# A change to a kernel

A Trainium2 kernel in raw Bass. Each change is traced through the code before it is run; then its result is given, and at the end why.

## The inputs

From the reference program:

~~~python
D_MODEL = 2048
BATCH = 1
SEQ = 256
DEPTH = 1
EPS = 1e-6
N_BRANCH = 3
BRANCH_WIDTH = D_MODEL // 4
SGU_GROUPS = 8
SGU_GROUP_DIM = BRANCH_WIDTH // SGU_GROUPS
SGU_CHUNK = 128
MOBA_HEADS = 8
MOBA_HEAD_DIM = BRANCH_WIDTH // MOBA_HEADS
MOBA_BLOCK = 256
MOBA_TOPK = 3
MOBA_QBLOCK = 64
POOL_WINDOWS = (2, 4, 8, 16)
POOL_GROUPS = 4
POOL_GROUP_DIM = BRANCH_WIDTH // POOL_GROUPS
IN_SPLIT_POINTS = tuple(BRANCH_WIDTH * i for i in range(1, 7))
IN_WIDTH = 6 * BRANCH_WIDTH + N_BRANCH * D_MODEL
D_FF = 11 * D_MODEL // 4
CONV_WIDTH = 3
N_MOD = 6
_first_inputs = first_inputs
_narrow_inputs = first_inputs
N_META = 16
MLA_HEADS = 16
Q_LORA = 512
KV_LORA = 512
QK_NOPE = 128
QK_ROPE = 64
V_HEAD = 128
ROPE_THETA = 10000.0
Q_BLOCK = 128
SSM_WIDTH = 1024
SSM_GROUP = 16
SSM_GROUPS = SSM_WIDTH // SSM_GROUP
SSM_STATE = 64
DT_MIN = 1e-3
DT_MAX = 1e-1
N_BRANCH_2 = 2
D_FF_2 = -(-8 * D_MODEL // (3 * 256)) * 256
OFF_Q = Q_LORA
OFF_KV = OFF_Q + KV_LORA
def setup_inputs(seed=0):
    out = dict(first_inputs(seed))
    for name, value in second_inputs(seed + 1).items():
        if name != "x":
            out[name + "_2"] = value
    return out
def setup_inputs(seed=0):
    import zlib
    import numpy as np
    out = dict(_drawn_inputs(seed))
    spreads = {}
    factors = {'meta_tokens_2': 8.0,
     'norm_mix_2': 8.0,
     'w_in_2': 4.114,
     'norm_q_2': 8.0,
     'w_q_up_2': 8.0,
     'norm_kv_2': 8.0,
     'w_kv_up_2': 7.282,
     'w_attn_proj_2': 7.275,
     'ssm_lambda_re_2': 64.0,
     'ssm_lambda_im_2': 64.0,
     'ssm_log_step_2': 64.0,
     'ssm_b_re_2': 64.0,
     'ssm_b_im_2': 64.0,
     'ssm_c_re_2': 64.0,
     'ssm_c_im_2': 64.0,
     'ssm_d_2': 5.05,
     'w_glu_val_2': 4.436,
     'w_glu_gate_2': 8.0,
     'w_out_2': 3.797,
     'norm_ffn_2': 64.0,
     'norm_final_2': 7.662}
    for name, (base, spread) in spreads.items():
        noise = np.random.default_rng([zlib.crc32(name.encode()), seed]).standard_normal(out[name].shape)
        drawn = base * np.exp(spread * noise) if base else spread * noise
        out[name] = __import__('jax').numpy.asarray(drawn.astype(out[name].dtype))
    for name, factor in factors.items():
        out[name] = (out[name] * factor).astype(out[name].dtype)
    return out
~~~

## The kernel

This version passes the check below. Parts that the changes do not touch are left out, as marked.

~~~python
from contextlib import ExitStack, contextmanager
import numpy as np
import concourse.bass as bass
from concourse import mybir
F32 = mybir.dt.float32
F32R = mybir.dt.float32r
ALU = mybir.AluOpType
ACT = mybir.ActivationFunctionType
AX = mybir.AxisListType
P = 128
D = 2048
KD = D // P
S = 256
TT = S // P
# ... lines 15 to 17 left out
C = 512
GK = 4
BW = 512
NMOD = 6
FF = 5632
KF = FF // P
FC = FF // 256
# ... lines 25 to 44 left out
CH_DOWN2 = CH_DOWN1 + 4 + 4 + 8 + 4 + 8 + 4 + FC
CH_OUT2 = CH_DOWN2 - FC - 4
# ... lines 47 to 55 stand in the diff
DOWN_TILES = [4] * 8 + [3] * 4
G_IN1, G_MERGE, G_OUT1, G_UP, G_DOWN = 72, 12, 16, 88, 48
G_IN2, G_HEADS, G_PROJ, G_GLU, G_OUT2 = 48, 16, 16, 16, 16
N_GROUPS = G_IN1 + G_MERGE + G_OUT1 + G_UP + G_DOWN + G_IN2 + G_HEADS + G_PROJ + G_GLU + G_OUT2 + G_UP + G_DOWN
# ... lines 60 to 65 stand in the diff
    @property
    def n(self):
        if self.i is None:
            return self.base + self.k
        return self.i * self.per + (self.base + self.k)
    @property
    def slot(self):
        return self.base + self.k
    def on_bank(self, b):
        if self.i is None:
            return (self.base + self.k + 1 - b) // 2
        return self.i * (self.per // 2) + (self.base + self.k + 1 - b) // 2
    def early(self, n):
        return self.i is None and self.base + self.k < n
    def add(self, n=1):
        self.k += n
@contextmanager
def engine_loop(eng, times, *tallies):
    with eng.Fori(0, times) as i:
        for t, per in tallies:
            t.base, t.k, t.i, t.per = t.base + t.k, 0, i, per
        yield i
        for t, per in tallies:
            assert t.k == per, [(a.k, b) for a, b in tallies]
    for t, per in tallies:
        t.base, t.k, t.i = t.base + per * times, 0, None
class Chain:
    def __init__(self, eng, sem):
        self.eng, self.sem, self.t = eng, sem, Tally()
# ... lines 95 to 98 left out
def block_program(nc, a, out):
    with ExitStack() as ctx:
# ... lines 101 to 107 left out
        def sem(name):
            if name not in sems:
                sems[name] = ctx.enter_context(nc.semaphore(name))
            return sems[name]
        raw = at("w_raw", [P, 4, GK, C], 0)
# ... lines 113 to 122 left out
        wconv = small("conv_taps", [P, FC, 4, 4])
        mcol = small("mod_cols", [P, (NMOD - 2) * D // P])
        ones = small("ones", [P, 1])
        cond = small("cond", [P, KD])
        ssq = small("sumsq", [P, 8])
        rstd = small("rstd", [P, 8])
# ... lines 129 to 138 left out
        def u(name, shape, kb, dt=F32):
            return at(name, shape, U + kb, dt)
        ada1 = [u(f"ada1_{j}", [P, GK, C], 104 + 8 * j) for j in range(2)]
# ... lines 142 to 146 left out
        modr3 = u("mod_rows3", [D // P, P], 75.5)
        X0 = 64 - U
        h1T = [u("h1T_hi", [P, KD, S], 0, F32R), u("h1T_lo", [P, KD, S], 16, F32R)]
# ... lines 150 to 158 stand in the diff
        yp = u("pool_y", [P, 4, S], 88)
        sgug = u("sgu_g", [P, BW], 92)
# ... lines 161 to 240 left out
        tp = [ctx.enter_context(nc.psum_tensor(f"tp{i}", [P, C], F32)) for i in range(2)]
        ms = [ctx.enter_context(nc.psum_tensor(f"ms{i}", [P, C], F32)) for i in range(2)]
        block = ctx.enter_context(nc.Block())
# ... lines 244 to 249 stand in the diff
        tp_full, tp_hi = sem("tp_full"), sem("tp_hi")
        tp_free = [sem("tp_free0"), sem("tp_free1")]
        vt = brow[:].rearrange("p a b -> p (a b)")[:, 0:8 * NCH].rearrange("p (r q c) -> p r q c", r=2, q=4)
        sqj = brow[:, 0]
        gcol, gmix = mcol[:, 0:KD], mcol[:, KD:2 * KD]
# ... lines 255 to 262 stand in the diff
        def bank(n):
            return acc[n % 2]
        @block.sync
        def _(sp):
            def load(slot, src):
# ... lines 268 to 293 stand in the diff
                    sp.dma_start(a["g1_dram"][n], gs1[n % 2][:]).then_inc(g1_saved[n % 2], 16)
            for s in range(G_MERGE):
                sp.wait_ge(pe_used, G_IN1 + s + 1)
# ... lines 297 to 303 left out
            for s in range(G_OUT1):
                g_ = G_IN1 + G_MERGE + s
                sp.wait_ge(pe_used, g_ + 1)
                load(s % 4, a["w_stream"][g_ + 4])
                if s + 2 < A_OUT:
                    sp.wait_ge(mod_used, A_IN + s + 1)
                    load_ada(ada2, s % 2, a["ada_stream"][N_FRONT + A_IN + s + 2])
            def stream(g0, g1):
                with sp.Fori(0, (g1 - g0) // 4) as i:
                    for j in range(4):
                        sp.wait_ge(pe_used, i * 4 + (g0 + j + 1))
                        load(j, row(a["w_stream"], i * 4 + (g0 + j + 4)))
            def one(g_):
                sp.wait_ge(pe_used, g_ + 1)
# ... lines 318 to 385 left out
        def _(pool):
# ... lines 387 to 389 left out
            def fetch(name, dst, src):
                pool.dma_start(dst, src).then_inc(sem("ld_" + name), 16)
            def bc(row):
                return row.partition_broadcast(P)
            def rsqrt_mean(width, parts):
                pool.wait_ge(sem("ssq"), norms.n + 1)
# ... lines 396 to 400 left out
                pool.sem_inc(sem("rstd"), 1)
            chain(g.memset(mhalf[:], -0.5))
# ... lines 403 to 411 stand in the diff
            fetch("small", ssmd[:], a["ssm_d"])
            fetch("tril", tril[:], a["tril"])
            rsqrt_mean(D, [(P, 0, 2)])
            def bias_row(n):
# ... lines 416 to 422 stand in the diff
            fetch("pool_c", poolm[:], a["pool_m"])
# ... lines 424 to 435 left out
            def save_mod(count, src, n0, n1):
                pool.wait_ge(sem("mod_rows"), count)
                pool.dma_start(a["mod_dram"][n0:n1].rearrange("a (b p) -> (a b) p", p=P), src).then_inc(sem("mod_saved"), 16)
            def gate_back(i):
# ... lines 440 to 444 left out
                else:
# ... lines 446 to 452 stand in the diff
            pool.wait_ge(sem("y3_lo"), 4)
            fetch("x", x[:], a["x"].rearrange("(t p) d -> p t d", p=P))
            def rsqrt_chunks(so_far):
# ... lines 456 to 464 left out
                pool.sem_inc(sem("rstd"), 1)
# ... lines 466 to 469 left out
            def roots(so_far, sums, n):
# ... lines 471 to 473 left out
                def root(o, src):
                    chain(g.tensor_scalar(o, src, 1.0 / D, EPS, ALU.mult, ALU.add))
                    chain(g.tensor_tensor(o, o, mhalf[:, 0:2], ALU.pow))
                    pool.sem_inc(sem("rstd"), 1)
# ... lines 478 to 483 left out
                pool.wait_ge(sem("sums"), 4 * n - 2)
                add(r2, sums[:, :, 0], sums[:, :, 1])
                for c in (2, 3):
                    pool.wait_ge(sem("sums"), 4 * n - 3 + c)
# ... lines 488 to 491 left out
            pool.wait_ge(sem("mod_rows"), 1)
# ... lines 493 to 501 left out
            pool.wait_ge(sem("ssq"), norms.n + 1)
# ... lines 503 to 509 left out
            pool.sem_inc(sem("rstd"), 1)
# ... lines 511 to 657 left out
            for n in range(8):
                if n >= 2:
                    pool.wait_ge(sem("g_used"), n - 1)
                if n == 4:
                    pool.wait_ge(pe_used, G_BEFORE_HEADS + G_HEADS + G_PROJ)
# ... lines 663 to 665 left out
            pool.wait_ge(pe_used, N_GROUPS - G_DOWN)
# ... lines 667 to 669 left out
        def _(act):
            chain = Chain(act, sem("act_chain"))
            m, rounds, his = Tally(), Tally(), Tally()
            sc = nc.scalar
# ... lines 674 to 680 stand in the diff
                act.wait_ge(tp_full, rounds.n + 1)
                sc.activation(dst, tp[rounds.slot % 2][:, 0:w], ACT.Copy).then_inc(tp_hi, 1)
                rounds.add()
            def turns_hi(dst, n):
                for k in range(n // 2):
                    turn_hi(dst[:, 2 * k:2 * k + 2, :].rearrange("p a b -> p (a b)"))
            def squares(src, junk, where, cs, more=False):
                for k, c in enumerate(cs):
                    ins = sc.activation(junk(k), src(k), ACT.Square, accum_out=ssq[:where, c:c + 1])
                    if k < len(cs) - 1 or more:
                        chain(ins)
                return ins
# ... lines 693 to 702 stand in the diff
                    if m.n >= 4 * BRANCH + 6 and m.n % 4 == 2 and m.n < 4 * (BRANCH + 12) + 6:
                        gate((m.n - 6) // 4 - BRANCH)
            def gate(n):
                act.wait_ge(acc_free, BRANCH + n + 1)
# ... lines 707 to 712 left out
            def copy_round(r, dst, w):
                act.wait_ge(tp_full, r + 1)
                sc.activation(dst, tp[r % 2][:, 0:w], ACT.Copy).then_inc(tp_free[r % 2], 1)
            def hi_round(r, dst):
                act.wait_ge(tp_full, r + 1)
                sc.activation(dst, tp[r % 2][:], ACT.Copy).then_inc(tp_hi, 1)
            def pool_out(r):
                act.wait_ge(sem("pool_y"), r + 1)
                for q in range(2):
                    k = 2 * r + q
# ... lines 723 to 745 stand in the diff
                act.wait_ge(sem("max"), units.n + 1)
                s, f = units.slot % 2, units.slot % 4
                sc.activation(sct[:, s, 0:w], sct[:, s, 0:w], ACT.Exp, bias=nmax[:, f:f + 1],
                              accum_out=rsum[:, f:f + 1]).then_inc(sem("exp"), 1)
                units.add()
            def qk_copy(hp):
                r = R1[f"qk{hp}"]
                act.wait_ge(tp_full, r + 1)
                q = qkT[:, hp % 2].rearrange("p a b -> p (a b)")
                sc.activation(q[:, 0:S], tp[r % 2][:, 0:S], ACT.Copy, scale=SCALE1)
                sc.activation(q[:, S:2 * S], tp[r % 2][:, S:2 * S], ACT.Copy).then_inc(tp_free[r % 2], 1)
            for hp in range(4):
                b = 4 * BRANCH + 10 * hp
                to(b + 2)
                qk_copy(hp)
# ... lines 761 to 778 stand in the diff
                to(G_IN1 + 3 * n + 6)
# ... lines 780 to 789 left out
            def bank_squares(n, ready):
                act.wait_ge(pe_used, ready)
# ... lines 792 to 794 left out
            def x_squares(sums, n, new):
# ... lines 796 to 798 left out
                act.sem_inc(sem("sums"), 1)
            def normed(y, n, new, root):
                act.wait_ge(sem("x_new"), new)
                act.wait_ge(sem("rstd"), root)
# ... lines 803 to 805 left out
            def hi_mod(n):
                for k in range(2 * n, 2 * n + 2):
                    act.wait_ge(tp_full, rounds.n + 1)
                    for q in range(2):
                        kk = 2 * k + q
                        ins = sc.activation(h2T[0][:, kk], tp[rounds.slot % 2][:, q * S:(q + 1) * S], ACT.Identity,
                                            scale=scol2[:, 0, kk:kk + 1], bias=mcol[:, KD + kk:KD + kk + 1])
                    ins.then_inc(tp_hi, 1)
                    rounds.add()
            def hi_gain(dst, col, n, off=0):
                for k in range(2 * n, 2 * n + 2):
                    act.wait_ge(tp_full, rounds.n + 1)
                    for q in range(2):
                        kk = 2 * k + q
                        ins = sc.activation(dst[:, kk, off:off + S], tp[rounds.slot % 2][:, q * S:(q + 1) * S], ACT.Copy,
                                            scale=col[:, kk:kk + 1])
# ... lines 822 to 832 left out
            act.wait_ge(sem("mod_cols"), 3)
# ... lines 834 to 845 left out
            def up1(c, last=False):
# ... lines 847 to 849 left out
                for f in range(4):
                    ins = sc.activation(zc[:, f], bank(upc.slot)[:].rearrange("p a (b s) -> p (a b) s", s=S)[:, f],
                                        ACT.Identity, scale=wconv[:, bass.ds(c, 1), f, 2:3].rearrange("p a b -> p (a b)"),
                                        bias=wconv[:, bass.ds(c, 1), f, 3:4].rearrange("p a b -> p (a b)"))
# ... lines 854 to 888 left out
                        act.sem_inc(sem("ssq"), 1)
# ... lines 890 to 913 left out
            squares(lambda k: qlat[:, k], lambda k: latsq[:], P, (0, 1)).then_inc(sem("ssq"), 1)
            act.wait_ge(sem("lat"), 2)
            act.wait_ge(sem("ssq"), SSQ_LAT)
            squares(lambda k: kvlat[:, k], lambda k: latsq[:], P, (3, 4), True)
            squares(lambda k: kvlat[:META, 2], lambda k: latsq[:META, :], META, (5,)).then_inc(sem("ssq"), 1)
# ... lines 919 to 1069 left out
            act.wait_ge(sem("rstd"), NORMS_X3 + 1)
            sc.activation(fin[:, 1], fin[:, 1], ACT.Copy, scale=rstd[:, 1:2]).then_inc(sem("fin1"), 1)
        @block.vector
        def _(dve):
            chain = Chain(dve, sem("dve_chain"))
            m, chunks, rounds, los, norms = Tally(), Tally(), Tally(), Tally(), Tally()
            v = nc.vector
            def split():
                s = m.slot
                dve.wait_ge(hi_made, m.n + 1)
                v.tensor_tensor(wlo[:, s % 4], raw[:, s % 4], whi[:, s % 4].bitcast(F32), ALU.subtract).then_inc(lo_made, 1)
                m.add()
            def finish(n=4):
                for _ in range(n):
                    split()
                dve.wait_ge(pe_used, m.n - 2)
# ... lines 1086 to 1088 left out
            def turn_lo(lo, hi, w=2 * S):
                dve.wait_ge(tp_hi, los.n + 1)
                v.tensor_tensor(lo, tp[rounds.slot % 2][:, 0:w], hi.bitcast(F32), ALU.subtract).then_inc(tp_free[rounds.slot % 2], 1)
                los.add()
                rounds.add()
            def turns_lo(dst, n):
                for k in range(n // 2):
                    lo, hi = (d[:, 2 * k:2 * k + 2, :].rearrange("p a b -> p (a b)") for d in (dst[1], dst[0]))
                    turn_lo(lo, hi)
            def turn_copy(parts):
                dve.wait_ge(tp_full, rounds.n + 1)
# ... lines 1100 to 1102 left out
                ins.then_inc(tp_free[rounds.slot % 2], 1)
                rounds.add()
            def turned():
                for b in range(2):
                    dve.wait_ge(tp_free[b], rounds.on_bank(b))
            def rstd_wait():
                dve.wait_ge(sem("rstd"), norms.n + 1)
# ... lines 1110 to 1134 stand in the diff
                dve.wait_ge(ada_in[b], (adas.on_bank(b) + 1) * 16)
                for q in range(GK):
                    k = g * GK + q
# ... lines 1138 to 1141 left out
                dve.sem_inc(mod_used, 1)
                if g == GK - 1:
                    dve.sem_inc(mod_acc, 1)
# ... lines 1145 to 1151 stand in the diff
                o = pg[:, c] if n < 0 else gs1[n % 2][:]
# ... lines 1153 to 1163 stand in the diff
                dve.wait_ge(tp_full, r + 1)
                chain(v.tensor_tensor(mcol[:, 4 * j:4 * j + 4], mcol[:, 4 * j:4 * j + 4], tp[r % 2][:, 0:4], ALU.add))
                dve.sem_inc(tp_free[r % 2], 1)
            def lo_round(r, lo, hi):
                dve.wait_ge(tp_hi, los.n + 1)
                v.tensor_tensor(lo, tp[r % 2][:], hi.bitcast(F32), ALU.subtract).then_inc(tp_free[r % 2], 1)
                los.add()
            def mod_bias(c0, c1, total):
                dve.wait_ge(mod_sum, total)
                v.tensor_tensor(mcol[:, c0:c1], mcol[:, c0:c1], ms[0][:, 0:c1 - c0], ALU.add).then_inc(sem("mod_cols"), 1)
            def pooled(r):
                dve.wait_ge(sem("pooled"), r + 1)
                v.tensor_copy(pooledT[:, 2 * r:2 * r + 2].rearrange("p a b -> p (a b)"), ms[0][:]).then_inc(sem("pooledT"), 1)
            def pool_lo(r):
# ... lines 1178 to 1184 stand in the diff
            dve.wait_ge(sem("p_act"), 1)
            for t in range(TT):
                chain(v.reduce_sum(ssq[:, 6 + t:7 + t], pg[:, V_, t], AX.X))
# ... lines 1188 to 1201 stand in the diff
                o = pg[:, V_, t].rearrange("p (g d) -> p g d", g=8)
                chain(v.tensor_tensor(o, ms[t][:].rearrange("p (g d) -> p g d", g=8),
# ... lines 1204 to 1220 stand in the diff
                s, f = units.slot % 2, units.slot % 4
                chain(v.scalar_tensor_tensor(sct[:, s, 0:w], a_, scale, b_, ALU.mult, ALU.add))
# ... lines 1223 to 1225 left out
            def pair_lo(hp):
                dve.wait_ge(sem("y3_hi"), hp + 1)
                v.tensor_tensor(y3T[1][:, 1, hp], ms[1][:, 0:S], y3T[0][:, 1, hp].bitcast(F32), ALU.subtract).then_inc(sem("y3_lo"), 1)
            slopes = [2.0 ** (-(8.0 / HEADS1) * (h + 1)) for h in range(HEADS1)]
            dve.wait_ge(sem("ld_dist"), 16)
            for hp in range(4):
                b = 4 * BRANCH + 10 * hp
                for n in range(4):
# ... lines 1234 to 1241 stand in the diff
                        pair_lo(hp - 1)
                    to(b + 5 + 2 * n)
                    f = u_ % 4
# ... lines 1245 to 1255 stand in the diff
                f = outs.slot % 4
                dve.wait_ge(sem("exp"), 16 + outs.n + 1)
# ... lines 1258 to 1264 left out
            for i in range(G_MERGE):
# ... lines 1266 to 1269 left out
                dve.wait_ge(pe_used, G_IN1 + i + 1)
# ... lines 1271 to 1296 left out
            def lo_mod(n):
                for k in range(2 * n, 2 * n + 2):
                    dve.wait_ge(tp_hi, los.n + 1)
                    for q in range(2):
                        kk = 2 * k + q
# ... lines 1302 to 1308 left out
            def lo_gain(lo, hi, col, n, off=0):
                for k in range(2 * n, 2 * n + 2):
                    dve.wait_ge(tp_hi, los.n + 1)
                    for q in range(2):
                        kk = 2 * k + q
# ... lines 1314 to 1334 left out
                        dve.wait_ge(sem("mod_cols"), 2)
                        dve.wait_ge(sem("ld_cols"), 16)
                        v.scalar_tensor_tensor(scol2[:, 0], mcol[:, 2 * KD:3 * KD], 1.0, scol2[:, 1], ALU.add, ALU.mult).then_inc(sem("mod_cols"), 1)
# ... lines 1338 to 1393 left out
            dve.sem_inc(sem("mod_rows"), 1)
# ... lines 1395 to 1405 left out
                        dve.wait_ge(sem("rstd"), R_META)
# ... lines 1407 to 1489 left out
            lr, li, stp, mag, phi, kk, sn, cs, t9, t10 = (scol[:, j] for j in (0, 1, 3, 4, 5, 6, 7, 8, 9, 10))
# ... lines 1491 to 1588 left out
            def scale(j, n):
# ... lines 1590 to 1721 left out
        def _(pe):
            m, chunks, rounds = Tally(), Tally(), Tally()
            mm, tr = nc.tensor.matmul, nc.tensor.transpose
# ... lines 1725 to 1773 left out
            def turn(blocks):
                if not rounds.early(2):
                    pe.wait_ge(tp_free[rounds.slot % 2], rounds.on_bank(rounds.slot % 2))
                t = tp[rounds.slot % 2]
                for src, c in blocks:
                    n = src.shape[0]
                    w = int(np.prod(src.shape[1:]))
                    ins = tr(t[0:w, c:c + n], src, ident[0:n, 0:n])
                ins.then_inc(tp_full, 1)
                rounds.add()
            def turns(src, n):
                for k in range(n // 2):
                    turn([(src[:, t, (2 * k + q) * P:(2 * k + q + 1) * P], q * S + t * P) for q in range(2) for t in range(TT)])
            def turned():
# ... lines 1788 to 1815 stand in the diff
                    for q in range(GK):
                        k = g * GK + q
# ... lines 1818 to 1823 stand in the diff
                    if g == 0:
                        begin_chunk()
                    rows_group(bank(chunks.slot - 1), h1T, g)
            def copied(r):
                pe.wait_ge(tp_free[r % 2], r // 2 + 1)
            def ring(name):
                r = rounds.n
                assert R1[name] == r, (name, r)
                pe.wait_ge(tp_free[r % 2], rounds.on_bank(r % 2))
                return tp[r % 2]
            def product(j):
                t = ring(f"mod{j}")
                pe.wait_ge(mod_acc, sums.n + 1)
                for f in range(4):
                    ins = mm(t[:, f:f + 1], macc1[j % 2][:, f * P:(f + 1) * P], ones[:], start=True, stop=True)
                ins.then_inc(tp_full, 1)
                rounds.add()
                sums.add()
            def mod_product(macc, col):
                pe.wait_ge(mod_acc, sums.n + 1)
# ... lines 1844 to 1855 left out
            def pool_y(r):
# ... lines 1857 to 1859 left out
                for q in range(2):
# ... lines 1861 to 1874 stand in the diff
            for t in range(TT):
# ... lines 1876 to 1900 stand in the diff
                turn([(pg[:, Q_ + w_, t, hp * P:(hp + 1) * P], (2 * w_ + t) * P) for w_ in range(2) for t in range(TT)])
            def scores1(hp, n):
                h, qt = divmod(n, 2)
# ... lines 1904 to 1930 left out
            for hp in range(4):
# ... lines 1932 to 1935 left out
                qk_turn(hp)
# ... lines 1937 to 1967 stand in the diff
                pe.wait_ge(sem("merged"), n + 1)
                for k in range(2 * n, 2 * n + 2):
                    turn([(merged[:, t, (2 * k + q) * P:(2 * k + q + 1) * P], q * S + t * P) for q in range(2) for t in range(TT)])
# ... lines 1971 to 2020 left out
            pe.wait_ge(sem("mod_cols"), 4)
# ... lines 2022 to 2264 left out
                    pe.wait_ge(sem("rstd"), NORMS_X3)
# ... lines 2266 to 2274 left out
def kernel(**inputs):
# ... lines 2276 to 2321 left out
    w_ada = np.concatenate([g["w_ada"][:, D:2 * D], g["w_ada"][:, :D], g["w_ada"][:, 2 * D:]], 1)
    b_ada = g["b_ada"].reshape(-1)
    feed = {"w_stream": np.stack(stream), "ada_stream": np.stack(groups(w_ada))}
# ... lines 2325 to 2334 stand in the diff
    feed["norm_ffn"], feed["norm_final"] = g["norm_ffn_2"].reshape(KD, P).T, f["norm_final_2"]
    feed["meta"] = f["meta_tokens_2"]
    taps = np.concatenate([g["w_conv"], g["b_conv"][None]], 0).reshape(4, 2, FC, 2, P)
# ... lines 2338 to 2372 left out
    feed["rope_cols"] = np.stack([np.tile(np.cos(angT), (4, 1)),
                                  np.tile(np.concatenate([-np.sin(angT), np.sin(angT)]), (2, 1))], 1).astype(one)
    feed["eyek"] = np.concatenate([np.tile(np.eye(32, dtype=one), (4, 1)), np.zeros((P, P - 32), one)], 1)
    nc = bacc.Bacc("TRN2", target_bir_lowering=False, num_devices=1)
    feed = {k: np.ascontiguousarray(v) for k, v in feed.items()}
# ... lines 2378 to 2389 left out
~~~

## The check

Each version is built for the chip and then run in the instruction-level simulator with its race detector on. The run must end, and the outputs must be finite and agree with the reference within bounds. A version can fail by a data race, a semaphore race, a deadlock, NaN or inf, wrong values, a read of memory that it has not written, or a refusal by the build. The simulator fills memory that was never written with NaN and refuses most reads of bytes that still belong to an earlier tile.

## Change 1, to the kernel above

~~~diff
--- before.py
+++ after.py
@@ -47,9 +47,11 @@
 R_OUT1, R_META, R_DOWN1, NORMS_X3 = 3, 5, 6, 10
 BRANCH = 6
 V_, U_, Z_, Q_, K_, VA_ = range(BRANCH)
-ROUNDS1 = ["mod0", "ws0", "ws1", "mod1", "sgu0", "sgu1", "mod2", "qk0", "p0", "p1", "mod3", "p2", "p3", "qk1",
-           "p4", "mod4", "p5", "p6", "p7", "qk2", "mod5", "p8", "p9", "p10", "p11", "qk3", "mod6",
-           "p12", "p13", "p14", "mod7", "p15", "mod_rows1", "mod8"]
+ROUNDS1 = ["ws0", "ws1", "mod0", "sgu0", "sgu1", "mod1", "qk0", "mod2", "p0", "p1", "p2", "p3", "qk1", "mod3",
+           "p4", "p5", "p6", "mod4", "p7", "qk2", "mod_rows1", "p8", "p9", "mod5", "p10", "p11", "qk3",
+           "p12", "mod6", "p13", "p14", "p15", "mod7", "mod8"]
+N_EARLY = 8
+SIDE = [8, 9] + list(range(10, 67, 2)) + [67, 68, 70, 71, 72]
 R1 = {n: 8 + i for i, n in enumerate(ROUNDS1)}
 R_MERGE = 8 + len(ROUNDS1)
 CH_GATES2 = 18 + 12 + 4 + FC + 4 + 4
@@ -60,6 +62,7 @@
 G_BEFORE_HEADS = G_IN1 + G_MERGE + G_OUT1 + G_UP + G_DOWN + G_IN2
 N_FRONT = 2 * D // C * (KD // GK)
 A_IN, A_OUT, A_UP = 36, 12, 16
+assert len(SIDE) == A_IN
 class Tally:
     def __init__(self):
         self.base, self.k, self.i, self.per = 0, 0, None, 0
@@ -150,9 +153,10 @@
         pg = u("proj", [P, BRANCH, TT, C], 32)
         gs1 = [u(f"gates_out{j}", [P, TT, C], 56 + 4 * j) for j in range(2)]
         gb1 = [u(f"gates_in{j}", [P, TT, C], 32 + 4 * j) for j in range(3)]
-        h1 = u("h1", [P, TT, D], 56)
+        adaf = [u(f"ada_first{j}", [P, GK, C], 40 + 8 * j) for j in range(4)]
+        xT = u("xT", [P, KD, S], 72)
+        xm = u("x_mod", [P, GK, S], 96)
         tril = u("tril", [P, P], 88)
-        row1, rowT1 = u("row1", [P, 2, D], 32), u("rowT1", [P, D], 48)
         y3T = [u("y3T_hi", [P, 3, 4, S], 64, F32R), u("y3T_lo", [P, 3, 4, S], 76, F32R)]
         wsn = u("sgu_w", [P, 8, P], 56)
         wsT = u("sgu_wT", [P, 8, P], 60)
@@ -244,6 +248,7 @@
         raw_in = [sem(f"raw_in{i}") for i in range(4)]
         ada_used, hi_made, lo_made, pe_used = sem("ada_used"), sem("hi_made"), sem("lo_made"), sem("pe_used")
         ada_in = [sem("ada_in0"), sem("ada_in1")]
+        first_in = [sem(f"first_in{i}") for i in range(4)]
         mod_used, mod_acc, mod_sum = sem("mod_used"), sem("mod_acc"), sem("mod_sum")
         acc_free = sem("acc_free")
         g1_saved = [sem("g1_saved0"), sem("g1_saved1")]
@@ -255,8 +260,10 @@
         wflat = wconv[:].rearrange("p a b c -> p (a b c)")
         metaT = wflat[:, 0:KD * META].rearrange("p (k s) -> p k s", s=META)
         sums2 = wflat[:, 256:264].rearrange("p (t c) -> p t c", c=4)
+        bcol, pcol = wflat[:, 0:2 * KD].rearrange("p (i k) -> p i k", k=KD), wflat[:, 2 * KD:3 * KD]
+        acol, scol1 = wflat[:, 3 * KD:4 * KD], wflat[:, 4 * KD:5 * KD]
         rrow = wconv[:].rearrange("p a b c -> p (a b c)")[:, 0:S]
-        modr1 = wconv[0:2 * D // P].rearrange("p a b c -> p (a b c)")[:, 0:P]
+        modr1 = wconv[0:D // P].rearrange("p a b c -> p (a b c)")[:, 0:P]
         zc = brow[:].rearrange("p a b -> p (a b)").rearrange("p (f s) -> p f s", f=4)
         def cols(t, n, w=C):
             return t[:, :, n * w:(n + 1) * w]
@@ -268,26 +275,33 @@
                 sp.dma_start(raw[:, slot].rearrange("p k c -> p (k c)"), src).then_inc(raw_in[slot], 16)
             def row(t, g):
                 return t[bass.ds(g, 1)].rearrange("g p n -> (g p) n")
-            for j in range(4):
-                load(j, a["ada_stream"][j])
-            with sp.Fori(1, N_FRONT // 4) as i:
-                for j in range(4):
-                    sp.wait_ge(ada_used, (i - 1) * 4 + j + 1)
-                    load(j, row(a["ada_stream"], i * 4 + j))
-            for j in range(4):
-                sp.wait_ge(ada_used, N_FRONT - 3 + j)
-                load(j, a["w_stream"][j])
+            def first(p):
+                c, r = divmod(p, 2 * GK)
+                h, g = divmod(r, GK)
+                if p >= 4:
+                    sp.wait_ge(ada_used, p - 3)
+                sp.dma_start(adaf[p % 4][:].rearrange("p k c -> p (k c)"),
+                             a["ada_stream"][(h * 4 + c) * GK + g]).then_inc(first_in[p % 4], 16)
+            def early(s):
+                if s >= 4:
+                    sp.wait_ge(pe_used, s - 3)
+                load(s % 4, a["w_stream"][s % 2 * 4 + s // 2])
+            for p in range(N_FRONT):
+                first(p)
+                if p >= 7 and p % 4 == 3:
+                    early(p // 4 - 1)
+            early(N_EARLY - 1)
             def load_ada(dst, slot, src):
                 sp.dma_start(dst[slot][:].rearrange("p k c -> p (k c)"), src).then_inc(ada_in[slot], 16)
-            for j in range(2):
-                load_ada(ada1, j, a["ada_stream"][N_FRONT + j])
-            for s in range(G_IN1):
+            for s in range(4, G_IN1):
                 sp.wait_ge(pe_used, s + 1)
                 load(s % 4, a["w_stream"][s + 4])
-                r = s // 2 - 1
-                if s % 2 == 0 and s and r + 2 < A_IN:
-                    sp.wait_ge(mod_used, r + 1)
-                    load_ada(ada1, r % 2, a["ada_stream"][N_FRONT + r + 2])
+                if s in (5, 6):
+                    load_ada(ada1, s - 5, a["ada_stream"][N_FRONT + s - 5])
+                for r in range(A_IN - 2):
+                    if SIDE[r] == s:
+                        sp.wait_ge(mod_used, r + 1)
+                        load_ada(ada1, r % 2, a["ada_stream"][N_FRONT + r + 2])
                 n = s // 4 - BRANCH - 1
                 if s % 4 == 3 and n >= 0:
                     sp.wait_ge(sem("g1_act"), n + 1)
@@ -403,9 +417,9 @@
             g.memset(ones[:], 1.0).then_inc(sem("ones"), 1)
             fetch("cond", cond[:], a["c"])
             fetch("x", x[:], a["x"].rearrange("(t p) d -> p t d", p=P))
-            fetch("rows1", row1[:].rearrange("p a b -> p (a b)"), bc(a["b_ada"][0]))
-            fetch("rows1", rowT1[:], bc(a["g_pre_mix"]))
             fetch("ident", ident[:], a["ident"])
+            fetch("first_cols", bcol, a["b_ada_first"])
+            fetch("first_cols", pcol, a["g_pre_mix"])
             fetch("mcol", mcol[:], a["b_ada_cols"])
             fetch("small", sgub[:], a["sgu_b"])
             fetch("small", pscale[:], a["pool_scale"])
@@ -416,7 +430,7 @@
                 fetch(f"brow{n % 2}", brow[:, n % 2], bc(a["b_in"][0, n * C:(n + 1) * C]))
             bias_row(0)
             bias_row(1)
-            pool.wait_ge(sem("h1"), 8)
+            pool.wait_ge(ada_used, N_FRONT)
             pool.wait_ge(tp_full, 8)
             fetch("sguw", wsn[:], a["sgu_w"])
             fetch("sgug", sgug[:], bc(a["sgu_g"]))
@@ -446,7 +460,7 @@
                     pool.wait_ge(sem("pooledT"), 2)
                     pool.wait_ge(tp_full, R1["sgu1"] + 1)
                 fetch(f"g1_{br}", gb1[br][:], a["g1_dram"][4 * br + n])
-            save_mod(1, modr1, 0, 2)
+            save_mod(1, modr1, 0, 1)
             for i in range(12):
                 gate_back(i)
             pool.wait_ge(sem("mod_saved"), 16)
@@ -674,7 +688,7 @@
             def split():
                 s = m.slot
                 up = 0 if m.i is None else m.i * (m.per // 4)
-                act.wait_ge(raw_in[s % 4], (up + (N_FRONT + s) // 4 + 1) * 16)
+                act.wait_ge(raw_in[s % 4], (up + s // 4 + 1) * 16)
                 sc.activation(whi[:, s % 4], raw[:, s % 4], ACT.Copy).then_inc(hi_made, 1)
                 m.add()
             def turn_hi(dst, w=2 * S):
@@ -693,10 +707,18 @@
             act.wait_ge(sem("ld_cond"), 16)
             sc.activation(cond[:], cond[:], ACT.Silu).then_inc(sem("cond"), 1)
             act.wait_ge(sem("ld_x"), 16)
-            squares(lambda k: x[:, k], lambda k: h1[:, k], P, (0, 1)).then_inc(sem("ssq"), 1)
-            split()
-            split()
-            turns_hi(h1T[0], KD)
+            xflat = xT[:].rearrange("p k s -> p (k s)")
+            squares(lambda k: x[:, k], lambda k: xflat[:, k * D:(k + 1) * D], P, (0, 1)).then_inc(sem("ssq"), 1)
+            for r in range(KD // 2):
+                act.wait_ge(tp_full, r + 1)
+                sc.activation(xflat[:, r * C:(r + 1) * C], tp[r % 2][:], ACT.Copy).then_inc(tp_free[r % 2], 1)
+            for c in range(4):
+                act.wait_ge(sem("mod_evac"), c + 1)
+                for k in range(GK * c, GK * c + GK):
+                    ins = sc.activation(h1T[0][:, k], xT[:, k], ACT.Identity, scale=acol[:, k:k + 1], bias=scol1[:, k:k + 1])
+                ins.then_inc(sem("h1_hi"), 1)
+                split()
+                split()
             def to(s):
                 while m.n <= s:
                     split()
@@ -723,23 +745,23 @@
                     ins = sc.activation(yp[:, k], ms[1][:, q * S:(q + 1) * S], ACT.Copy, scale=pscale[:, k:k + 1])
                 chain(ins)
                 sc.activation(y3T[0][:, 2, 2 * r:2 * r + 2], yp[:, 2 * r:2 * r + 2], ACT.Copy).then_inc(sem("yp_hi"), 1)
-            to(5)
+            to(9)
             gelu(V_)
-            to(9)
+            to(10)
             gelu(U_)
-            to(10)
+            to(12)
             act.wait_ge(sem("v_cent"), 1)
             squares(lambda k: pg[:, V_, k], lambda k: sc1[:].rearrange("p a b -> p (a b)"), P, (0, 1)).then_inc(sem("ssq"), 1)
-            to(11)
+            to(13)
             for r in range(2):
                 copy_round(R1[f"ws{r}"], wsT[:, 4 * r:4 * r + 4].rearrange("p a b -> p (a b)"), C)
-            to(18)
+            to(20)
             for r in range(2):
                 hi_round(R1[f"sgu{r}"], y3T[0][:, 0, 2 * r:2 * r + 2].rearrange("p a b -> p (a b)"))
             act.wait_ge(sem("ld_small"), 48)
-            to(21)
+            to(23)
             pool_out(0)
-            to(24)
+            to(26)
             pool_out(1)
             units = Tally()
             def exps(sct, w):
@@ -761,18 +783,18 @@
                 for n in range(4):
                     w = (n % 2 + 1) * P
                     to(b + 5 + 2 * n)
+                    if (hp, n) == (2, 0):
+                        r = R1["mod_rows1"]
+                        act.wait_ge(tp_full, r + 1)
+                        chain(sc.activation(modr1[0:D // P], tp[r % 2][0:D // P, 0:P], ACT.Copy))
+                        act.sem_inc(tp_free[r % 2], 1)
+                        act.sem_inc(sem("mod_rows"), 1)
                     exps(sc1, w)
                     to(b + 6 + 2 * n)
                     copy_round(R1[f"p{4 * hp + n}"], pT1[:, n % 2, 0:w], w)
                 to(b + 13)
                 act.wait_ge(sem("pv1"), 4 * (hp + 1))
                 sc.activation(y3T[0][:, 1, hp], ms[1][:, 0:S], ACT.Copy).then_inc(sem("y3_hi"), 1)
-            to(70)
-            r = R1["mod_rows1"]
-            act.wait_ge(tp_full, r + 1)
-            chain(sc.activation(modr1[0:2 * D // P], tp[r % 2][0:2 * D // P, 0:P], ACT.Copy))
-            act.sem_inc(tp_free[r % 2], 1)
-            act.sem_inc(sem("mod_rows"), 1)
             to(73)
             rounds.add(R_MERGE - rounds.n)
             for n in range(4):
@@ -1110,25 +1132,29 @@
                 norms.add()
             def scaled(dst, src, c, row, np_=P):
                 return v.scalar_tensor_tensor(dst, src, rstd[:np_, c:c + 1], row, ALU.mult, ALU.mult)
-            dve.wait_ge(sem("ld_rows1"), 32)
-            for n in range(2 * D // C):
-                c = slice(n % 4 * C, (n % 4 + 1) * C)
-                r = row1[:, n // 4, c]
-                dve.wait_ge(ada_used, (n + 1) * 4)
-                chain(v.tensor_tensor(r, ms[n % 2][:], r, ALU.add))
+            rstd_wait()
+            for t in range(TT):
+                v.tensor_scalar(x[:, t], x[:, t], rstd[:, t:t + 1], None, ALU.mult).then_inc(sem("xn"), 1)
+            dve.wait_ge(sem("ld_first_cols"), 32)
+            for c in range(4):
+                dve.wait_ge(ada_used, 2 * GK * (c + 1))
+                k = slice(GK * c, GK * c + GK)
+                v.tensor_tensor(scol1[:, k], ms[c % 2][:, GK:2 * GK], bcol[:, 1, k], ALU.add)
+                chain(v.tensor_tensor(acol[:, k], ms[c % 2][:, 0:GK], bcol[:, 0, k], ALU.add))
+                chain(v.scalar_tensor_tensor(acol[:, k], acol[:, k], 1.0, pcol[:, k], ALU.add, ALU.mult))
                 dve.sem_inc(sem("mod_evac"), 1)
-                if n < 4:
-                    chain(v.scalar_tensor_tensor(r, r, 1.0, rowT1[:, c], ALU.add, ALU.mult))
-                    if n == 0:
-                        rstd_wait()
-                for t in range(TT):
-                    if n < 4:
-                        chain(scaled(h1[:, t, c], x[:, t, c], t, r))
-                    else:
-                        v.tensor_tensor(h1[:, t, c], h1[:, t, c], r, ALU.add).then_inc(sem("h1"), 1)
-            split()
-            split()
-            turns_lo(h1T, KD)
+                if c == 0:
+                    for b in range(2):
+                        dve.wait_ge(tp_free[b], KD // 4)
+                for i in range(GK):
+                    kk = GK * c + i
+                    ins = v.tensor_scalar(xm[:, i], xT[:, kk], acol[:, kk:kk + 1], scol1[:, kk:kk + 1], ALU.mult, ALU.add)
+                chain(ins)
+                dve.wait_ge(sem("h1_hi"), c + 1)
+                v.tensor_tensor(h1T[1][:, k], xm[:], h1T[0][:, k].bitcast(F32), ALU.subtract).then_inc(sem("h1"), 1)
+                split()
+                split()
+            dve.wait_ge(sem("h1"), 4)
             adas = Tally()
             def ada_group(slots, macc, g):
                 b = adas.slot % 2
@@ -1145,7 +1171,7 @@
                 adas.add()
             def evac(c):
                 n = c - BRANCH
-                dve.wait_ge(pe_used, 4 * c + 4)
+                dve.wait_ge(pe_used, 4 * c + 4 if c else N_EARLY - 1)
                 dve.wait_ge(sem(f"ld_brow{c % 2}"), (c // 2 + 1) * 16)
                 if n >= 2:
                     dve.wait_ge(g1_saved[n % 2], 16 * (n // 2))
@@ -1153,11 +1179,13 @@
                 v.tensor_tensor(o, bank(c)[:], brow[:, c % 2:c % 2 + 1, :].to_broadcast([P, TT, C]), ALU.add).then_inc(acc_free, 1)
             def to(s):
                 while m.n <= s:
-                    r = m.n // 2 - 1
-                    if m.n % 2 == 0 and r < A_IN:
+                    if m.n in SIDE:
+                        r = SIDE.index(m.n)
                         ada_group(ada1, macc1[r // 4 % 2], r % 4)
                     split()
-                    if m.n % 4 == 2 and m.n < 4 * (BRANCH + 12) + 6:
+                    if m.n == N_EARLY + 1:
+                        evac(0)
+                    elif m.n % 4 == 2 and m.n < 4 * (BRANCH + 12) + 6:
                         evac((m.n - 6) // 4)
             def mod_cols(j):
                 r = R1[f"mod{j}"]
@@ -1178,7 +1206,7 @@
                 dve.wait_ge(sem("yp_hi"), r + 1)
                 k = slice(2 * r, 2 * r + 2)
                 v.tensor_tensor(y3T[1][:, 2, k], yp[:, k], y3T[0][:, 2, k].bitcast(F32), ALU.subtract).then_inc(sem("yp_lo"), 1)
-            to(8)
+            to(10)
             dve.wait_ge(sem("ld_mcol"), 16)
             dve.wait_ge(sem("ld_small"), 48)
             dve.wait_ge(sem("ld_sgug"), 16)
@@ -1188,14 +1216,13 @@
                 chain(v.tensor_scalar(ssq[:, 6 + t:7 + t], ssq[:, 6 + t:7 + t], 1.0 / BW, None, ALU.mult))
                 chain(v.tensor_scalar(pg[:, V_, t], pg[:, V_, t], ssq[:, 6 + t:7 + t], None, ALU.subtract))
             dve.sem_inc(sem("v_cent"), 1)
-            to(10)
-            mod_cols(0)
-            to(12)
+            to(14)
             rstd_wait()
             for t in range(TT):
                 chain(scaled(pg[:, V_, t], pg[:, V_, t], t, sgug[:]))
             dve.sem_inc(sem("v_norm"), 1)
-            to(14)
+            mod_cols(0)
+            to(16)
             dve.wait_ge(sem("p_act"), 2)
             for t in range(TT):
                 dve.wait_ge(sem("sgu_mix"), t + 1)
@@ -1204,17 +1231,17 @@
                                       sgub[:].unsqueeze(2).to_broadcast([P, 8, 64]), ALU.add))
                 chain(v.tensor_tensor(pg[:, U_, t], pg[:, V_, t], pg[:, U_, t], ALU.mult))
             dve.sem_inc(sem("y_sgu"), 1)
-            to(18)
-            mod_cols(1)
+            to(20)
             for r in range(2):
                 lo_round(R1[f"sgu{r}"], *(d[:, 0, 2 * r:2 * r + 2].rearrange("p a b -> p (a b)") for d in (y3T[1], y3T[0])))
-            to(19)
+            to(21)
             pooled(0)
             to(22)
+            mod_cols(1)
+            to(24)
             pool_lo(0)
             pooled(1)
-            to(26)
-            mod_cols(2)
+            to(27)
             pool_lo(1)
             units = Tally()
             def softmax_in(sct, w, a_, scale, b_):
@@ -1234,8 +1261,11 @@
                     h, qt = divmod(n, 2)
                     u_, w = 4 * hp + n, (qt + 1) * P
                     to(b + 4 + 2 * n)
-                    if n == 3 - hp:
-                        mod_cols(3 + hp)
+                    j = {(0, 1): 2, (1, 0): 3, (2, 0): 4, (2, 3): 5, (3, 3): 6}.get((hp, n))
+                    if j:
+                        mod_cols(j)
+                    if j == 3:
+                        dve.sem_inc(sem("mod_cols"), 1)
                     dve.wait_ge(sem("sc_full"), u_ + 1)
                     softmax_in(sc1, w, dist[:, qt, 0:w], slopes[2 * hp + h], ms[0][:, 0:w])
                     if hp and n == 0:
@@ -1245,11 +1275,10 @@
                     dve.wait_ge(sem("exp"), u_ + 1)
                     chain(v.reciprocal(rinv[:, f:f + 1], rsum[:, f:f + 1]))
                     v.tensor_scalar(sc1[:, u_ % 2, 0:w], sc1[:, u_ % 2, 0:w], rinv[:, f:f + 1], None, ALU.mult).then_inc(sem("p_scaled"), 1)
-            to(66)
-            mod_cols(7)
-            dve.sem_inc(sem("mod_cols"), 1)
             to(68)
             pair_lo(3)
+            to(69)
+            mod_cols(7)
             rounds.add(R_MERGE - rounds.n)
             outs = Tally()
             def unit_out(dst, src):
@@ -1788,28 +1817,18 @@
                 for b in range(2):
                     pe.wait_ge(tp_free[b], rounds.on_bank(b))
             pe.wait_ge(sem("cond"), 1)
-            modc = Tally()
-            def mods():
-                for n in range(2):
-                    if not modc.early(2):
-                        pe.wait_ge(sem("mod_evac"), modc.n - 1)
-                    for g in range(4):
-                        pe.wait_ge(raw_in[g], (modc.n + 1) * 16)
-                        for q in range(GK):
-                            k = g * GK + q
-                            ins = mm(ms[n][:], cond[:, k:k + 1].to_broadcast([P, P]), raw[:, g, q], start=k == 0, stop=k == KD - 1)
-                        ins.then_inc(ada_used, 1)
-                    modc.add()
-            mods()
-            with engine_loop(pe, N_FRONT // 8 - 1, (modc, 2)) as i:
-                mods()
-            pe.wait_ge(sem("ld_ident"), 16)
-            for n in range(4):
-                pe.wait_ge(sem("h1"), 2 * n + 2)
-                for k in range(2 * n, 2 * n + 2):
-                    turn([(h1[:, t, (2 * k + q) * P:(2 * k + q + 1) * P], q * S + t * P) for q in range(2) for t in range(TT)])
-            turned()
-            sums = Tally()
+            def first_mods(c, h):
+                if c >= 2 and h == 0:
+                    pe.wait_ge(sem("mod_evac"), c - 1)
+                for g in range(GK):
+                    p = (2 * c + h) * GK + g
+                    pe.wait_ge(first_in[p % 4], (p // 4 + 1) * 16)
+                    for q in range(GK):
+                        k = g * GK + q
+                        for f in range(4):
+                            ins = mm(ms[c % 2][:, h * GK + f:h * GK + f + 1], adaf[p % 4][:, q, f * P:(f + 1) * P], cond[:, k:k + 1],
+                                     start=k == 0 and f == 0, stop=k == KD - 1, skip_group_check=True)
+                    ins.then_inc(ada_used, 1)
             def rows_group(b, xT, g):
                 s = begin_group()
                 for t in range(TT):
@@ -1818,6 +1837,21 @@
                         ins = three(b[:, t], xT[0][:, k, t * P:(t + 1) * P], xT[1][:, k, t * P:(t + 1) * P],
                                     whi[:, s, q], wlo[:, s, q], k == 0, k == KD - 1)
                 end_group(ins)
+            first_mods(0, 0)
+            first_mods(0, 1)
+            pe.wait_ge(sem("ld_ident"), 16)
+            pe.wait_ge(sem("xn"), TT)
+            for k in range(KD // 2):
+                turn([(x[:, t, (2 * k + q) * P:(2 * k + q + 1) * P], q * S + t * P) for q in range(2) for t in range(TT)])
+            chunks.add(2)
+            for c in range(4):
+                for n in range(2):
+                    if c < 3:
+                        first_mods(c + 1, n)
+                    if n == 0:
+                        pe.wait_ge(sem("h1"), c + 1)
+                    rows_group(bank(n), h1T, c)
+            sums = Tally()
             def to(s):
                 while m.n <= s:
                     g = m.n % 4
@@ -1861,14 +1895,14 @@
                     ins = mm(ms[1][:, q * S:(q + 1) * S], poolw[:, 2 * r + q], pooledT[:, 2 * r + q], start=True, stop=True)
                 ins.then_inc(sem("pool_y"), 1)
             pe.wait_ge(sem("ones"), 1)
-            to(7)
-            product(0)
-            to(9)
+            to(10)
             pe.wait_ge(sem("sguw_m"), 1)
             for r in range(2):
                 ring(f"ws{r}")
                 turn([(wsn[:, 4 * r + q], q * P) for q in range(4)])
-            to(12)
+            to(11)
+            product(0)
+            to(14)
             copied(R1["ws0"])
             copied(R1["ws1"])
             pe.wait_ge(sem("v_norm"), 1)
@@ -1876,25 +1910,22 @@
                 for g in range(8):
                     ins = mm(ms[t][:, g * 64:(g + 1) * 64], wsT[:, g], pg[:, V_, t, g * 64:(g + 1) * 64], start=True, stop=True)
                 ins.then_inc(sem("sgu_mix"), 1)
-            to(15)
-            product(1)
-            to(16)
+            to(18)
             pe.wait_ge(sem("y_sgu"), 1)
             for k in range(2):
                 ring(f"sgu{k}")
                 turn([(pg[:, U_, t, (2 * k + q) * P:(2 * k + q + 1) * P], q * S + t * P) for q in range(2) for t in range(TT)])
-            to(17)
+            to(19)
+            product(1)
             pe.wait_ge(sem("ld_pool_c"), 32)
             pe.wait_ge(acc_free, Z_ + 1)
             pooled(0)
-            to(19)
+            to(21)
             pool_y(0)
-            to(20)
+            to(22)
             pooled(1)
-            to(22)
+            to(23)
             pool_y(1)
-            to(23)
-            product(2)
             def qk_turn(hp):
                 pe.wait_ge(acc_free, K_ + 1)
                 ring(f"qk{hp}")
@@ -1937,31 +1968,31 @@
                 to(b + 1)
                 if hp:
                     pv1(hp - 1, 3)
-                if hp == 3:
-                    product(6)
+                if hp == 1:
+                    product(3)
                 to(b + 2)
                 scores1(hp, 0)
                 to(b + 3)
+                if hp == 0:
+                    product(2)
                 if hp == 2:
-                    product(5)
+                    pe.wait_ge(sem("mod_cols"), 1)
+                    ring("mod_rows1")
+                    turn([(mcol[:, 0:D // P], 0)])
                 for n in range(3):
                     to(b + 4 + 2 * n)
                     p1_turn(hp, n)
                     scores1(hp, n + 1)
                     to(b + 5 + 2 * n)
                     pv1(hp, n)
-                    if n + hp == 1:
+                    if (hp, n) in ((1, 2), (2, 1), (3, 0)):
                         product(3 + hp)
-            to(63)
-            product(7)
             to(64)
             p1_turn(3, 3)
             to(65)
             pv1(3, 3)
-            to(68)
-            pe.wait_ge(sem("mod_cols"), 1)
-            ring("mod_rows1")
-            turn([(mcol[:, 0:2 * D // P], 0)])
+            to(66)
+            product(7)
             to(71)
             product(8)
             def merged_turns(n):
@@ -2325,10 +2356,11 @@
     feed["x"] = f["x"][0]
     feed["c"] = f["c"][0].reshape(KD, P).T
     feed["b_in"] = branch(g["b_in"]).reshape(1, -1)
-    feed["b_ada"] = np.concatenate([b_ada[D:2 * D], b_ada[:D]])[None]
+    feed["b_ada_first"] = np.stack([b_ada[D:2 * D].reshape(KD, P).T, b_ada[:D].reshape(KD, P).T], 1)
     feed["b_ada_cols"] = b_ada[2 * D:].reshape(-1, P).T
-    for name in ("g_pre_mix", "g_post_mix", "g_post_ffn"):
+    for name in ("g_post_mix", "g_post_ffn"):
         feed[name] = g[name]
+    feed["g_pre_mix"] = g["g_pre_mix"].reshape(KD, P).T
     feed["g_pre_ffn"] = g["g_pre_ffn"].reshape(KD, P).T
     feed["sgu_g"] = g["sgu_norm_g"]
     feed["norm_mix"], feed["norm_q"], feed["norm_kv"] = g["norm_mix_2"].reshape(KD, P).T, g["norm_q_2"], g["norm_kv_2"]
~~~

### Trace

1. Hunks in order.
- ROUNDS1 is reordered, and N_EARLY and SIDE are new.
- h1, row1 and rowT1 become adaf (U+40..72), xT (72..88) and xm (96..100).
- first_in is new. bcol, pcol, acol and scol1 are put in wconv. modr1 is halved.
- SP: `first`/`early` loads, and ada1 loads by SIDE.
- Pool: column fetches, and a wait on `ada_used`.
- ACT: no N_FRONT in raw_in, xT copies, h1T by Identity, moved `to` points, mod_rows1 moved.
- DVE: x normed in place, columns from ms, xm, new evac(0) and moved mod_cols.
- PE: first_mods, interleaved groups 0..7, moved products and mod_rows1.
- Host: feeds as columns.

2. first_mods and written bits. Column h*4+f of ms[c%2] gets `start=k==0 and f==0`. Does one column's start spoil another? By the Trainium skill's PSUM page, a start clears the bits of the whole bank on the written quadrants, and later columns then overwrite. At k=0, f=0 clears and f=1..3 overwrite. k=1..15 accumulate. The h=1 start clears bits only after the h=0 columns are complete, and their data stays. Reuse at c=2 waits mod_evac 1, and at c=3 mod_evac 2. Correct.

3. Values. Stream index (h*4+c)*4+g matches w_ada with D:2D first. bcol[:,0] is the D:2D bias. acol=(1+scale)*g, scol1=shift, and x was multiplied by rstd. `feed["b_ada_first"]` is [P,2,KD], as bcol. Correct.

4. ACT reads xT[:,0..3], which it wrote itself in copies r=0,1. mod_evac 1 does not cover those writes. Round 2 on PE waits tp_free[0]>=1 and round 3 waits tp_free[1]>=1, and ACT waited tp_full 3 and 4, so both copies had completed. For c>=1, mod_evac 2 follows DVE's tp_free waits of 4. Ordered. The squares' junk in xT precedes ssq, rstd, xn and tp_full, so it is ordered too.

5. Space. adaf (4 x 8 KiB) ends at 72, where xT (16 KiB) begins and runs to 88. tril is at 88, sgug at 92..94, xm at 96..100 and ada1 at 104. wsn at 56 is fetched after ada_used 32. pool_c is fetched after ada_used 32 while xm may still be in use. Where poolm lies is left out, so this stays open.

6. Early loads. early(s) loads stream[s%2*4+s//2], and group s=2c+n multiplies chunk n, k-group c. They agree. early(4) waits pe_used 1 before first(24). PE needs p=24 only after groups 0..3, and first(19) waits ada_used 16, met before p=16 is needed. raw_in for split s is (s//4+1)*16, since raw now holds only w_stream. evac(0) waits pe_used 7, and group 6 is the last on bank 0. evac(1) waits 8. No stall.

7. SIDE has 2+29+5=36 entries. ada load r+2 is issued at s=SIDE[r]. Load 2 at s=8 needs pe_used 9, while DVE needs it at split 10. Group 8 needs acc_free 1, given after split 8. Load 33 comes at s=68 and serves m.n=70. Correction: r+2=33 means r=31 and SIDE[31]=67, so it is issued at s=67, which needs only pe_used 68. Both fit.

8. Round names against PE order: ws0, ws1, mod0, sgu0, sgu1, mod1, qk0, mod2 (to 27), p0..p2, then p3, qk1, mod3, p4..p6, mod4 after pv1(1,2), p7, qk2, mod_rows1. This matches the list, with p3 and p7 turned in left-out lines as the `R1[name] == r` assertion demands. The names agree, but who frees each bank, and when?

9. First trips. mod0 is r=10. sgu1 (r=12) needs it freed, and DVE does so before to(16). mod1 is r=13 and mod2 (r=15) needs it, freed after to(22). mod2 is freed at (0,1), before p1 (r=17) can be scaled. mod3 is r=21 and is freed at (1,0) after to(38). DVE's split 38 needs ACT past qk_copy(1), and qk1 is r=20 on bank 0, waiting only on p2 (r=18). PE turns it without mod3. These pass.

10. Middle trip, mod4. R1["mod4"]=8+17=25, bank 1. R1["qk2"]=8+19=27, also bank 1. In `qk_turn(2)`, `ring` waits `tp_free[1] >= on_bank(1)` = (27+1-1)//2 = 13. The odd rounds 1,3,...,25 are exactly 13, so mod4 must have been freed. The only free of round 25 is in `mod_cols(4)`, which the new table puts at (2,0).

11. What does DVE need before that? With b=44 it first runs `to(b + 4 + 2 * n)` = to(48), so split 48 waits hi_made 49. That increment is ACT's split 48. ACT at hp=1 ends with `to(b + 13)` = to(47), leaving m.n=48. It then waits pv1 8, and at hp=2 runs `to(b + 2)` = to(46), which adds nothing, then `qk_copy(2)`, which waits `tp_full >= 28`. Only after that does `to(b + 5 + 2 * n)` = to(49) split 48. tp_full 28 is the transpose inside qk_turn(2).

12. So PE in qk_turn(2) waits for DVE's mod_cols(4), DVE waits for ACT's split 48, and ACT waits for PE's qk_turn(2). Could another increment break the ring? hi_made comes from ACT's `split` alone. p7 (r=26) frees bank 0, and ACT's eight first copies are already counted. ACT's pv1 wait of 8 probably blocks too, as pv1(1,3) follows qk_turn(2), but the cycle needs no such help. The removed code freed mod4 at `n == 3 - hp`, that is (1,2), before this point.

13. Remaining places. qk3 is r=34 on bank 0, needing p10 (r=32), which ACT frees. p11 (r=33) needs mod5 (r=31), freed at (2,3) before p11 is scaled. p14 (r=38) needs mod6 (r=36), but mod_cols(6) comes at (3,3), after DVE's to(64). ACT must then pass copy_round(p14) at to(64), which splits 64 first. DVE's sc_full for (3,3) is issued after p1_turn(3,2), but mod_cols(6) precedes that wait, so it is not another ring. mod_rows1 saves 16 columns after mod3; readers of mod_dram[1] are left out.

14. Weighing: values, bits and early loads hold. The xm overlap is only possible, while the three-engine cycle at qk2 is met on every schedule. The forecast is a deadlock in the third head pair.

Verdict before the run: it deadlocks (chance of passing: 4 in 100).

### Result

The version deadlocked.

~~~text
DeadlockException: Deadlock detected!
simulate(): machine quiescent with 15 timeline(s) still parked — deadlock:
  Core 0: PE waits for ACT, ACT waits for PE.
  The program has branches, so an instruction said to be still to come may never run.
  Core 0: PE is stuck at I-9309 (EventSemaphore, just before kernel.py:1810): tp_free1 (Sem123) is 12 and must be >= 13. ACT I-2133
~~~

## Trying a fix

Steps 10 to 12 found this: PE's stop at `tp_free1` 12, needing 13, is `qk_turn(2)` waiting for round 25, mod4. Its free must move to (1, 3): at (1, 2), `mod_cols(4)` would precede the `p_scaled` that PE needs before `product(4)`.

~~~diff
--- before.py
+++ after.py
@@ -1262,5 +1262,5 @@
                     u_, w = 4 * hp + n, (qt + 1) * P
                     to(b + 4 + 2 * n)
-                    j = {(0, 1): 2, (1, 0): 3, (2, 0): 4, (2, 3): 5, (3, 3): 6}.get((hp, n))
+                    j = {(0, 1): 2, (1, 0): 3, (1, 3): 4, (2, 3): 5, (3, 3): 6}.get((hp, n))
                     if j:
                         mod_cols(j)
~~~

At (1, 3) DVE's `to(44)` supplies the fifth `mod_acc` at `SIDE[19]` = 44, and ACT splits 44 before copying p6. PE issues `product(4)` before `qk_turn(2)`, and `mod_cols(4)` waits for nothing that PE issues after `product(4)`, so round 25 is freed before `qk_turn(2)`. By the same count mod5, mod6 and mod7 close no ring. What remains is a fault hidden behind the deadlock: `xm` against the unprinted place of `poolm`, or a reader of `mod_dram[1]`. Chance of passing: 82 in 100.

The patched version passed the check.

The run confirms that freeing `mod4` at (1, 3) lets the whole program end; it was not run on a chip. The patch cures the fault and keeps the reordered rounds, giving up only the later place for `mod_cols(4)`. "must move to (1, 3)" is true of the table's keys only: by the printed lines the call could also stand after `to(b + 5 + 2 * n)` in that same pass.

## Why change 1 failed

The rule comes from the code: PE may turn into a `tp` bank only after every earlier round on it is freed, so the freeing engine must not depend on anything behind that turn. Before the change `product(4)` ran at `n + hp == 1`, that is (1, 0), and its free came two passes later, still in the second head pair. A chip would hang too, since these are real semaphore waits in a cycle.

The trace in hindsight. The forecast was right. Steps 10 to 12 decided it, and the run of the patched version bears them out.

Step 12 holds, and one link can be made firmer. ACT already stops at `pv1` 8, before `qk_copy(2)`, where step 12 says only that it "probably" blocks. In the printed order `pv1(hp - 1, 3)` follows `qk_turn(2)`, so it does block, and ACT still waits for what lies behind that turn. The printed part of the report names only PE and ACT; that the missing free of `tp_free1` is DVE's `mod_cols(4)` follows from the printed code, and the patch, which moves only that call, bears it out.

Step 8 rests partly on left-out lines for the turns of p3 and p7. Step 5's doubt about `poolm` over `xm` and step 13's about readers of `mod_dram[1]` concern lines the repair keeps, and the patched version passes the check with them. Step 13's clearing of `mod6` at (3, 3) holds too: the patched version runs with that entry.

To carry over. When rounds in a two-bank ring are reordered, take each round's predecessor on its bank. Check that the engine freeing it needs nothing, directly or through another engine, that comes only after the waiting turn; here it was a split.
